# A change to a kernel

A Trainium2 kernel in raw Bass for eight cores. Each change is traced through the code before it is run; then its result is given, and at the end why.

## The inputs

From the reference program:

~~~python
D_MODEL = 2048
BATCH = 8
SEQ = 2048
DEPTH = 1
CHUNK = 64
SUB_CHUNK = 16
N_SUB = CHUNK // SUB_CHUNK
A_HEADS = 8
A_HEAD_DIM = 128
A_WIDTH = A_HEADS * A_HEAD_DIM
B_HEADS = 4
B_KEY_DIM = 128
B_VAL_DIM = 256
B_KEY_WIDTH = B_HEADS * B_KEY_DIM
B_VAL_WIDTH = B_HEADS * B_VAL_DIM
GK_RANK = 16
GATE_LOGIT_NORMALIZER = 16.0
IN_WIDTH = 4 * A_WIDTH + 2 * B_KEY_WIDTH + 2 * B_VAL_WIDTH + GK_RANK + 2 * D_MODEL
FFN_HIDDEN = -(-(8 * D_MODEL) // (3 * 256)) * 256
N_MOD = 6
EPS = 1e-6
kernel_name = "hgrn2_gla_parallel_hybrid_adaln"
def setup_inputs(seed: int = 0) -> dict:
    key = jax.random.key(seed)
    ks = jax.random.split(key, 20)
    D, L = D_MODEL, DEPTH
    def nrm(k, shape, s):
        return jax.random.normal(k, shape, jnp.float32) * s
    return {
        "x": nrm(ks[0], (BATCH, SEQ, D), 1.0),
        "c": nrm(ks[1], (BATCH, D), 1.0),
        "w_ada": nrm(ks[2], (L, D, N_MOD * D), 0.5 * D ** -0.5),
        "b_ada": nrm(ks[3], (L, N_MOD * D), 0.01),
        "norm1_w": 1.0 + nrm(ks[4], (L, D), 0.02),
        "w_in": nrm(ks[5], (L, D, IN_WIDTH), D ** -0.5),
        "w_gk2": nrm(ks[6], (L, GK_RANK, B_KEY_WIDTH), GK_RANK ** -0.5),
        "b_gk2": nrm(ks[7], (L, B_KEY_WIDTH), 0.01),
        "lb_param": nrm(ks[8], (L + 1, A_WIDTH), 0.5),
        "a_norm_w": 1.0 + nrm(ks[9], (L, A_HEAD_DIM), 0.02),
        "b_norm_w": 1.0 + nrm(ks[10], (L, B_VAL_DIM), 0.02),
        "w_up_a": nrm(ks[11], (L, A_WIDTH, D), A_WIDTH ** -0.5),
        "w_up_b": nrm(ks[12], (L, B_VAL_WIDTH, D), B_VAL_WIDTH ** -0.5),
        "w_o": nrm(ks[13], (L, D, D), D ** -0.5),
        "norm2_w": 1.0 + nrm(ks[14], (L, D), 0.02),
        "w_ffn_in": nrm(ks[15], (L, D, 2 * FFN_HIDDEN), D ** -0.5),
        "w_ffn_out": nrm(ks[16], (L, FFN_HIDDEN, D), FFN_HIDDEN ** -0.5),
        "final_norm_w": 1.0 + nrm(ks[17], (D,), 0.02),
    }
~~~

## The kernel

This version passes the check below. Parts that the changes do not touch are left out, as marked.

~~~python
import numpy as np
import concourse.bass as bass
import concourse.mybir as mybir
from concourse.bass_utils import run_bass_kernel_spmd
from contextlib import ExitStack
F32 = mybir.dt.float32
BF16 = mybir.dt.bfloat16
AF = mybir.ActivationFunctionType
ALU = mybir.AluOpType
D = 2048
T = 2048
ST = 1024
NST = T // ST
EPS = 1e-6
UNIT = 512
KB = 1024
NSLOT = 6
GK = 4
MPLAIN = 2
SM_BADA = 0
SM_N1 = 96
SM_N2 = 112
SM_NF = 128
SM_LB0 = 144
SM_LB1 = 152
SM_ANW = 160
SM_BNW = 161
SM_BGK = 163
SM_C = 167
SM_LO = 183
NSM = 184
TABLE = {AF.Tanh: 'S', AF.Silu: 'S', AF.Ln: 'L', AF.Exp: 'L'}
class Tl:
    def __init__(self, base, name, off, ncols, dtype, parts=128, p0=0, keys=None, gran=0):
        self.base, self.name, self.off, self.ncols, self.dtype = base, name, off, ncols, dtype
        self.parts, self.p0, self.fixed, self.gran = parts, p0, keys, gran
        self.esz = 2 if dtype == BF16 else 4
        size = ncols * self.esz
        if name == 'PS':
            ap = base[p0:p0 + parts, :]
            if dtype == BF16:
                ap = ap.bitcast(BF16)
            self.ap = ap[:, off // self.esz:off // self.esz + ncols]
            self.keys = keys
            return
        ap = base[p0:p0 + parts, off // 4:(off + size + 3) // 4]
        if dtype == BF16:
            ap = ap.bitcast(BF16)
        self.ap = ap
        unit = gran or UNIT
        self.keys = keys or tuple((name, unit, u) for u in range(off // unit, (off + size - 1) // unit + 1))
    def cols(self, lo, hi, p0=None, parts=None):
        return Tl(self.base, self.name, self.off + lo * self.esz, hi - lo, self.dtype,
                  self.parts if parts is None else parts, self.p0 if p0 is None else p0, self.fixed, self.gran)
class Key:
    def __init__(self, ap, keys):
        self.ap, self.keys = ap, keys
# ... lines 58 to 60 left out
LAT = {'pe': 0.21, 'act': 0.12, 'dve': 0.10, 'pool': 0.15}
class Graph:
    def __init__(self, nc, es):
        self.nc, self.es = nc, es
        self.eng = {'pe': nc.tensor, 'act': nc.scalar, 'dve': nc.vector, 'pool': nc.gpsimd, 'sp': nc.sync}
        self.ops = []
        self.lastw = {}
        self.readers = {}
        self.K = 0.0
        self.nsem = 0
    def newsem(self, name):
        self.nsem += 1
        return self.es.enter_context(self.nc.semaphore(f"{name}_{self.nsem}"))
    def op(self, eng, fns, reads=(), writes=(), cost=0.2, key=0.0, dsem=None, nbytes=0, table=None, after=(), lag=0.0):
        o = Op()
        o.lag = lag
        o.idx = len(self.ops)
        o.eng, o.cost, o.dsem, o.nbytes, o.table = eng, cost, dsem, nbytes, table
        o.fns = fns if isinstance(fns, (list, tuple)) else [fns]
        o.key = self.K + key + 1e-6 * o.idx
        preds = {}
        for t in reads:
            for k in t.keys:
                w = self.lastw.get(k)
                if w is not None:
                    preds[w] = 2
                if k[0] == 'PS':
                    for r in self.readers.get(k, ()):
                        if self.ops[r].eng != eng:
                            preds.setdefault(r, 1)
        for t in writes:
            for k in t.keys:
                w = self.lastw.get(k)
                if w is not None:
                    preds.setdefault(w, 1)
                for r in self.readers.get(k, ()):
                    preds.setdefault(r, 1)
        for a in after:
            preds.setdefault(a.idx, 1)
        preds.pop(o.idx, None)
        for t in reads:
            for k in t.keys:
                self.readers.setdefault(k, []).append(o.idx)
        for t in writes:
            for k in t.keys:
                self.lastw[k] = o.idx
                self.readers[k] = []
        o.preds = preds
        self.ops.append(o)
        return o
# ... lines 111 to 216 left out
def build_nc(trace=None):
    nc = bass.Bass("TRN2", target_bir_lowering=False)
    def din(name, shape):
        return nc.dram_tensor(name, list(shape), F32, kind="ExternalInput").ap()
# ... lines 221 to 227 left out
    w_ada_d = din("w_ada_l", [64, 128, 2048])
    w_in_d = din("w_in_l", [56, 128, 2048])
# ... lines 230 to 237 left out
    outT = nc.dram_tensor("outT", [16, 128, T], F32, kind="ExternalOutput").ap()
    with ExitStack() as es:
        g = Graph(nc, es)
        SBb = es.enter_context(nc.sbuf_tensor("SB", [128, 207 * KB // 4], F32))
        PSb = [es.enter_context(nc.psum_tensor(f"PS{i}", [128, 512], F32)) for i in range(8)]
        def sb(off, n, dt, parts=128):
            return Tl(SBb, 'SB', off, n, dt, parts)
        def bank(i, dt=F32):
            return Tl(PSb[i], 'PS', 0, 512 if dt == F32 else 1024, dt, keys=(('PS', i),))
        o = 0
        def const(n, dt, gran=0):
            nonlocal o
            t = Tl(SBb, 'SB', o, n, dt, gran=gran)
            if gran:
                t = Tl(SBb, 'SB', o, n, dt, keys=None, gran=gran)
            o += (n * t.esz + 63) // 64 * 64
            return t
# ... lines 255 to 279 left out
        WOF = 16 * KB
        HT = 44 * KB
        MG = 76 * KB
        Y = 108 * KB
        Z = 140 * KB
        def ring(off, n, cols, dt):
            esz = 2 if dt == BF16 else 4
            tiles = [sb(off + i * cols * esz, cols, dt) for i in range(n)]
            st = [0]
            def nxt():
                st[0] += 1
                return tiles[(st[0] - 1) % n]
            return nxt
        hT = [sb(HT + 2 * KB * k, 1024, BF16) for k in range(16)]
# ... lines 294 to 321 left out
        def dbank():
            dpos[0] += 1
            return dring[(dpos[0] - 1) % len(dring)]
        def sbank():
            spos[0] += 1
            return 4 + (spos[0] - 1) % 4
        wsem = [g.newsem("w") for _ in range(NSLOT)]
        wpos = [0]
        def isap(x):
            return isinstance(x, Tl)
        def act(out, in_, func, bias=None, scale=None, key=0.0):
            kw = {}
            if bias is not None:
                kw['bias'] = bias.ap if isap(bias) else bias
            if scale is not None:
                kw['scale'] = scale.ap if isap(scale) else scale
            aps = [x for x in (bias, scale) if isap(x)]
            n = in_.ncols
            cost = 0.19 + n * 0.000833 + 0.09 * len(aps)
            return g.op('act', lambda e: e.activation(out=out.ap, in_=in_.ap, func=func, **kw), reads=[in_] + aps,
                 writes=[out], cost=cost, key=key, table=TABLE.get(func))
        def tt(out, in0, in1, op, key=0.0, in1ap=None, outap=None, in0ap=None):
            return g.op('dve', lambda e: e.tensor_tensor(out=outap if outap is not None else out.ap,
                                                  in0=in0ap if in0ap is not None else in0.ap,
                                                  in1=in1ap if in1ap is not None else in1.ap, op=op),
                 reads=[in0, in1], writes=[out], cost=0.155 + in0.ncols * 0.00104, key=key)
        def padd(out, in0, in1, key=0.0):
            g.op('pool', lambda e: e.tensor_tensor(out=out.ap, in0=in0.ap, in1=in1.ap, op=ALU.add),
                 reads=[in0, in1], writes=[out], cost=0.3 + in0.ncols * 0.0027, key=key)
        def ts(out, in0, s1, s2, op0, op1, key=0.0):
            aps = [x for x in (s1, s2) if isap(x)]
            v1 = s1.ap if isap(s1) else s1
            v2 = s2.ap if isap(s2) else s2
            g.op('dve', lambda e: e.tensor_scalar(out=out.ap, in0=in0.ap, scalar1=v1, scalar2=v2, op0=op0, op1=op1),
                 reads=[in0] + aps, writes=[out], cost=0.16 + in0.ncols * 0.00052 + 0.05 * len(aps), key=key)
        def stt(out, in0, s, in1, op0, op1, key=0.0, accum=None):
            aps = [s] if isap(s) else []
            v = s.ap if isap(s) else s
            kw = {'accum_out': accum.ap} if accum is not None else {}
            return g.op('dve', lambda e: e.scalar_tensor_tensor(out=out.ap, in0=in0.ap, scalar=v, in1=in1.ap, op0=op0, op1=op1, **kw),
                 reads=[in0, in1] + aps, writes=[out] + ([accum] if accum is not None else []),
                 cost=0.2 + in0.ncols * 0.00104 + (0.1 if accum is not None else 0), key=key)
        def copy(out, in_, key=0.0, eng='dve', outap=None, inap=None, n=None):
            n = in_.ncols if n is None else n
            if eng == 'dve':
                f = 0.00052 if in_.name == 'SB' else 0.00104
                g.op('dve', lambda e: e.tensor_copy(out=outap if outap is not None else out.ap,
                                                    in_=inap if inap is not None else in_.ap),
                     reads=[in_], writes=[out], cost=0.155 + n * f, key=key)
            else:
                act(out, in_, AF.Copy, key=key)
        def dma(q, out, in_, sem, reads=(), writes=(), nbytes=0, key=0.0, after=(), lag=0.0):
            oa = out.ap if hasattr(out, 'keys') else out
            ia = in_.ap if hasattr(in_, 'keys') else in_
            return g.op(q, lambda e: e.dma_start(out=oa, in_=ia), reads=list(reads), writes=list(writes), dsem=sem,
                        nbytes=nbytes, cost=0.6, key=key, after=after, lag=lag)
        def memset(t, v):
            g.op('dve', lambda e: e.memset(t.ap, v), writes=[t], cost=0.1 + t.ncols * 0.001)
        def mm(fns, reads, writes, cost, key=0.0):
            g.op('pe', fns, reads=reads, writes=writes, cost=cost, key=key)
        hold = []
        def wload(src, ncols, key=0.0, after=(), lag=0.0):
            i = wpos[0] % NSLOT
            wpos[0] += 1
            t = sb(WOF + i * 4096, ncols, BF16)
            full = sb(WOF + i * 4096, 2048, BF16)
            dma('pool', t, src, wsem[i], writes=[full], nbytes=128 * ncols * 4, key=key - 20.0, after=list(after) + hold, lag=lag)
            return t
        def wpair(t, src, sem, key=0.0):
            dma('pool', t, src, sem, writes=[t], nbytes=512 * t.ncols, key=key - 20.0)
            return t
        def wload2(src, key=0.0, ncols=4096):
            wpos[0] += wpos[0] % 2
            i = wpos[0] % NSLOT
            wpos[0] += 2
            return wpair(sb(WOF + i * 4096, ncols, BF16), src, wsem[i], key)
        def H(t, hf):
            if isinstance(hf, tuple):
                return t.cols(hf[0], hf[0] + hf[1])
            return t.cols(hf * 512, hf * 512 + 512)
        def width(hf):
            return hf[1] if isinstance(hf, tuple) else 512
        def dense_half(w, acts, hf, evac, gk=GK):
            nk = len(acts)
            n = width(hf)
            p = bank(dbank()).cols(0, n)
            for k0 in range(0, nk, gk):
                ks = range(k0, min(nk, k0 + gk))
                fns = [(lambda e, k=k: e.matmul(p.ap, w.ap[:, k * 128:(k + 1) * 128], H(acts[k], hf).ap,
                                                start=(k == 0), stop=(k == nk - 1))) for k in ks]
                mm(fns, [w] + [H(acts[k], hf) for k in ks], [p], 0.000421 * n * len(ks))
                g.K += 0.000421 * n * len(ks)
            evac(hf, p)
        def product(p, w, acts, first, again=False):
            nk = len(acts)
            for k0 in range(0, nk, GK):
                ks = range(k0, min(nk, k0 + GK))
                fns = [(lambda e, k=k: e.matmul(p.ap, w.ap[:, k * 128:(k + 1) * 128], acts[k].ap,
                                                start=(first and k == 0), stop=(k == nk - 1),
                                                skip_group_check=again)) for k in ks]
                mm(fns, [w] + [acts[k] for k in ks], [p], 0.2154 * len(ks))
                g.K += 0.2154 * len(ks)
        def vtt(out, in0, in1, op, reads, writes, n, key=0.0):
            g.op('dve', lambda e: e.tensor_tensor(out=out, in0=in0, in1=in1, op=op), reads=reads, writes=writes,
                 cost=0.16 + n * 0.00052, key=key)
# ... lines 427 to 463 left out
        def rr(t, c):
            return t.ap.rearrange("p (n t) -> p n t", t=c)
# ... lines 466 to 480 left out
            def again():
                for i in range(hk):
                    mid = ev[i].cols(512, 1536)
                    s_ = sums[i].ap.rearrange("p (n c) -> p n c", n=1).broadcast_to([128, 2, 512])
                    vtt(rr(both[i], 512), rr(mid, 512), s_, ALU.add, [mid, sums[i]], [both[i]], 1024, key=-8.0)
            return bs, make, again
        def tt16(out, in0, in1, op, n):
            vtt(out.ap, in0.ap, in1.ap, op, [in0, in1], [out], n, key=-10.0)
        def dense(src, acts, evac, gk=GK, w=None):
            w = w or wload(src, len(acts) * 128)
            for hf in range(2):
                dense_half(w, acts, hf, evac, gk)
# ... lines 493 to 497 left out
        usem = [g.newsem("u") for _ in range(4)]
# ... lines 499 to 513 left out
        for t_ in persA + persB:
            memset(t_, 0.0)
        for t_, c_ in ((cm64, 64), (cm128, 128)):
            memset(t_, 1.0)
            g.op('dve', lambda e, t_=t_, c_=c_: e.memset(t_.ap.rearrange("p (n c) -> p n c", c=c_)[:, :, 0:1], 0.0),
                 writes=[t_], cost=0.1)
        def sm(c0, n=1):
            return smalls.cols(c0, c0 + n)
        tt(lbt, sm(SM_LB0, 8), sm(SM_LB1, 8), ALU.subtract)
        act(lbt, lbt, AF.Tanh, scale=0.5)
        ts(alpha, lbt, 0.25, 0.75, ALU.mult, ALU.add)
# ... lines 525 to 527 left out
        ts(bsc1, sm(SM_BADA + 16, 16), 1.0, None, ALU.add, ALU.bypass)
        def col(t, i):
            return t.cols(i, i + 1)
        def ada_chunk(m, w, key):
            stt(w, w, 1.0, cond, ALU.mult, ALU.mult, accum=col(modr, m), key=key)
        def norm_finish(acc, rs, hf):
            accs = acc if isinstance(acc, list) else [acc]
            p = bank(sbank()).cols(0, width(hf))
            mm([lambda e, n=n, a=a: e.matmul(p.ap, onesD.ap, H(a, hf).ap, start=(n == 0), stop=(n == len(accs) - 1))
                for n, a in enumerate(accs)], [onesD] + [H(a, hf) for a in accs], [p], 0.0018 * width(hf) * len(accs))
            act(H(rs, hf), p, AF.Ln, bias=EPS)
            act(H(rs, hf), H(rs, hf), AF.Exp, scale=-0.5)
        def phaseA_first():
            adar = ring(172 * KB, 8, 2048, BF16)
            asem = [g.newsem("a") for _ in range(8)]
            xall = [sb(Y + 4 * KB * k, 1024, F32) for k in range(16)]
            rs = sb(MG, 1024, F32)
            r_q = ring(MG + 4 * KB, 4, 1024, F32)
            nb = [bank(0), bank(1)]
            xl = [dma('sp', xall[k], xT[k, :, 0:ST], xsem[k], writes=[xall[k]], nbytes=1 << 19, key=-500) for k in range(16)]
            for k in range(16):
                q = r_q()
                act(q, xall[k], AF.Square, key=-300)
                for hf in range(2):
                    mm([lambda e, k=k, hf=hf, q=q: e.matmul(nb[hf].ap, onesD.ap, H(q, hf).ap, start=(k == 0), stop=(k == 15))],
                       [onesD, H(q, hf)], [nb[hf]], 0.87, key=-300)
            for hf in range(2):
                act(H(rs, hf), nb[hf], AF.Ln, bias=EPS, key=-300)
                act(H(rs, hf), H(rs, hf), AF.Exp, scale=-0.5, key=-300)
            ccol = sb(MG + 20 * KB, 16, BF16)
            act(ccol, sm(SM_C, 16), AF.Silu, key=-800)
            ws = []
            banks = [[bank(2 * j + hf) for hf in range(2)] for j in range(3)]
            hts = []
            gate = {1: 8, 2: 11}
            for kc in range(16):
                for i in range(2):
                    m = 16 * (1 - i) + kc
                    n = 2 * kc + i
                    w = adar()
                    dma('pool', w, w_adc_d[m], asem[n % 8], writes=[w], nbytes=1 << 20, key=-400 + n,
                        after=[xl[gate.get(n, 13)]] if 0 < n < 8 else ())
                    if n % 2 and n < 6:
                        ws.append(wload(w_in_d[(8, 0, 24)[n // 2]], 2048, key=-380 + n + 0.5, after=[xl[13]]))
                    p = bank(6 + i)
                    mm([lambda e, p=p, w=w, k=k: e.matmul(p.ap[:, 0:1], w.ap[:, k * 128:(k + 1) * 128], ccol.ap[:, k:k + 1],
                                                          start=(k == 0), stop=(k == 15)) for k in range(16)],
                       [w, ccol], [p], 1.0, key=-400)
                    if i == 0:
                        ts(col(a1, kc), p.cols(0, 1), col(bsc1, kc), sm(SM_N1 + kc), ALU.add, ALU.mult, key=-400)
                    else:
                        tt(col(mod, m), p.cols(0, 1), sm(SM_BADA + m), ALU.add, key=-400)
                for hf in range(2):
                    x = H(xall[kc], hf)
                    tt(x, x, H(rs, hf), ALU.mult, key=-350)
                for hf in range(2):
                    hts.append(act(H(hT[kc], hf), H(xall[kc], hf), AF.Identity, bias=col(mod, kc), scale=col(a1, kc), key=-350))
            for kc in range(16):
                for j in range(3):
                    for hf in range(2):
                        p = banks[j][hf]
                        mm([lambda e, p=p, j=j, hf=hf, kc=kc: e.matmul(p.ap, ws[j].ap[:, kc * 128:(kc + 1) * 128],
                                                                       H(hT[kc], hf).ap, start=(kc == 0), stop=(kc == 15))],
                           [ws[j], H(hT[kc], hf)], [p], 0.2154, key=-100)
            return banks, hts
        def next_squares(s, step):
            k, c = step // 4, step % 4
            x = sb((206, 15)[c % 2] * KB, 256, F32)
            rs = sb(40 * KB, 1024, F32)
            acc = rs.cols(c * 256, c * 256 + 256)
            dma('sp', x, xT[k, :, s * ST + c * 256:s * ST + c * 256 + 256], nsem[c % 2], writes=[x], nbytes=1 << 17, lag=4.0)
            if k:
                act(x, x, AF.Square, key=8)
                tt(acc, acc, x, ALU.add, key=8)
            else:
                act(acc, x, AF.Square, key=8)
            if k == 15 and c % 2:
                norm_finish(rs, rs, c // 2)
        def next_hidden(s, k):
            rs = sb(40 * KB, 1024, F32)
            n = k % 5
            x = sb((188 + 4 * n) * KB if n < 2 else MG + 4 * n * KB, 1024, F32)
            dma('sp', x, xT[k, :, s * ST:s * ST + ST], psem[1 + n], writes=[x], nbytes=1 << 19)
            for hf in range(2):
                tt(H(x, hf), H(x, hf), H(rs, hf), ALU.mult, key=8)
            for hf in range(2):
                act(H(hT[k], hf), H(x, hf), AF.Identity, bias=col(mod, k), scale=col(a1, k), key=8)
        class Hd:
            pass
        def scan(dst, src, mask):
            g.op('dve', lambda e: e.tensor_tensor_scan(out=dst.ap, data0=mask.ap, data1=src.ap, initial=0.0,
                                                       op0=ALU.mult, op1=ALU.add),
                 reads=[mask, src], writes=[dst], cost=1.22)
        def kdec(h, hf, eb, C):
            n = 512 // C
            b0, b1 = H(h.B0, hf), H(h.B1, hf)
            tt(b1, b0, eb, ALU.mult, outap=rr(b1, C), in0ap=rr(b0, C),
               in1ap=rr(eb, C)[:, :, C - 1:C].broadcast_to([128, n, C]))
            e_ = h.ebl.cols(hf * n, hf * n + n)
            copy(e_, eb, outap=e_.ap.rearrange("p (n o) -> p n o", o=1), inap=rr(eb, C)[:, :, C - 1:C], n=n)
        hcount = [0]
        def newhead(ne):
            h = Hd()
            h.B0, h.B1, h.B2, h.B5 = r_B0(), r_B1(), r_B2(), r_B5()
            h.B4 = [r_B4() for _ in range(ne)]
            h.ebl = ebl_t[hcount[0] % 3]
            hcount[0] += 1
            return h
        def vgroup(gi):
            ws = [wload(w_v_d[gi * 4 + i], 2048) for i in range(4)]
            vt = r_v[gi % 2]
            for tb in range(8):
                p = bank(dbank())
                for i in range(4):
                    fns = [(lambda e, i=i, j=j, p=p, tb=tb: e.matmul(p.ap, hT[4 * i + j].ap[:, tb * 128:(tb + 1) * 128],
                                                         ws[i].ap[:, j * 512:(j + 1) * 512],
                                                         start=(i == 0 and j == 0), stop=(i == 3 and j == 3)))
                           for j in range(4)]
                    mm(fns, [ws[i]] + [hT[4 * i + j].cols(tb * 128, tb * 128 + 128) for j in range(4)], [p], 0.2154 * 4)
                    g.K += 0.2154 * 4
                copy(vt.cols(tb * 512, tb * 512 + 512), p)
            return vt
        def frontA(i, h, pre={}):
            ebs = {}
            def ev_f(hf, p):
                th, b, eb, enb = r_th(), r_b(), r_eb(), r_enb()
                act(th, p, AF.Tanh, scale=0.5)
                act(b, th, AF.Ln, bias=col(alpha, i), scale=col(beta, i))
                scan(b, b, cm64)
                act(eb, b, AF.Exp)
                act(enb, b, AF.Exp, scale=-1.0)
                stt(H(h.B0, hf), th, 1.0, enb, ALU.subtract, ALU.mult)
                kdec(h, hf, eb, 64)
                ebs[hf] = eb
            def ev_q(hf, p):
                q = r_sq()
                act(q, p, AF.Silu)
                stt(H(h.B2, hf), q, col(nbeta, i), ebs[hf], ALU.mult, ALU.mult)
            def ev_g(hf, p):
                act(H(h.B4[0], hf), p, AF.Silu)
            for n_, c_, ev in (('f', 8 + i, ev_f), ('q', i, ev_q), ('g', 24 + i, ev_g)):
                if n_ in pre:
                    for hf in range(2):
                        ev(hf, pre[n_][hf])
                else:
                    dense(w_in_d[c_], hT, ev)
        def gk_low(after):
            dma('sp', wgk2, wgk2_d[:, :], csem[7], writes=[wgk2], nbytes=1 << 18, key=-30, after=after)
            dma('pool', wgkl, wgkl_d[:, :], csem[8], writes=[wgkl], nbytes=1 << 18, key=-30, after=after)
            copy(wg_hi, wgk2)
            tt(wg_lo, wgk2, wg_hi, ALU.subtract)
            for hf in range(2):
                p = bank(dbank())
                fns = [(lambda e, k=k, p=p, hf=hf: e.matmul(p.ap[32 * (k % 4):32 * (k % 4) + 32, :], wgkl.ap[:, k * 32:(k + 1) * 32],
                                                H(hT[k], hf).ap, start=(k < 4), stop=(k >= 12),
                                                tile_position=(0, 32 * (k % 4)))) for k in range(16)]
                mm(fns, [wgkl] + [H(t, hf) for t in hT], [p], 1.0)
                copy(gkh, p)
                stt(gkl[hf], gkh, sm(SM_LO), p, ALU.mult, ALU.add)
        def frontB(i, h):
            ebs, enbs = {}, {}
            for hf in range(2):
                p = bank(dbank())
                mm([lambda e, p=p, hf=hf, w_=w_, n_=n_: e.matmul(p.ap, w_.ap[:, i * 128:(i + 1) * 128], gkl[hf].ap,
                                                                 start=(n_ == 0), stop=(n_ == 1))
                    for n_, w_ in enumerate((wg_hi, wg_lo))], [wg_hi, wg_lo, gkl[hf]], [p], 0.43)
                b, eb, enb = r_b(), r_eb(), r_enb()
                act(b, p, AF.Exp, bias=col(nbgk, i), scale=-1.0)
                act(b, b, AF.Ln, bias=1.0)
                scan(b, b, cm128)
                act(eb, b, AF.Exp, scale=-1.0 / 16.0)
                act(enb, b, AF.Exp, scale=1.0 / 16.0)
                ebs[hf], enbs[hf] = eb, enb
            def ev_k(hf, p):
                tt(H(h.B0, hf), p, enbs[hf], ALU.mult)
                kdec(h, hf, ebs[hf], 128)
            def ev_q(hf, p):
                stt(H(h.B2, hf), p, 128.0 ** -0.5, ebs[hf], ALU.mult, ALU.mult)
            dense(w_in_d[36 + i], hT, ev_k)
            dense(w_in_d[32 + i], hT, ev_q)
            for ec in range(2):
                dense(w_in_d[48 + 2 * i + ec], hT, lambda hf, p, ec=ec: act(H(h.B4[ec], hf), p, AF.Silu))
        scount = [0, 0]
        def tail(h, C, dv, vt, vcol, pers, nw, ychunks):
            ne = dv // 128
            nch = 512 // C
            gs = 512 // dv
            ones = onesA if dv == 128 else onesB
            tb = bank(sbank(), BF16)
            fns = [(lambda e, b=b: e.transpose(tb.ap[:, b * 128:(b + 1) * 128], h.B1.ap[:, b * 128:(b + 1) * 128], ident.ap))
                   for b in range(8)]
            mm(fns, [h.B1, ident], [tb], 0.5)
            copy(h.B5, tb, eng='act')
            def stile(c):
                return r_S[(scount[0] + c // gs) % 3].cols((c % gs) * dv, (c % gs) * dv + dv)
            def sbf(c):
                return r_Sbf[(scount[1] + c // gs) % 4].cols((c % gs) * dv, (c % gs) * dv + dv)
            N = 2 * nch
            copy(stile(0), pers)
            for hf in range(2):
                sc = bank(sbank())
                fns = [(lambda e, j=j, b=4 * hf + j, sc=sc: e.matmul(
                    sc.ap[:, j * 128:(j + 1) * 128], h.B0.ap[:, b * 128:(b + 1) * 128],
                    h.B2.ap[:, b * 128:(b + 1) * 128], start=True, stop=True)) for j in range(4)]
                mm(fns, [H(h.B0, hf), H(h.B2, hf)], [sc], 0.25)
                B7 = r_B7()
                mk = m64 if C == 64 else m128
# ... lines 735 to 757 left out
                for ec in range(ne):
# ... lines 759 to 761 left out
                    for j in range(4):
# ... lines 763 to 767 left out
                        for cc in range(128 // C):
                            c = (128 // C) * b + cc
                            fns.append(lambda e, j=j, b=b, cc=cc, p=p, sb_=sbf(c).ap[:, ec * 128:ec * 128 + 128]: e.matmul(
                                p.ap[:, j * 128 + cc * C:j * 128 + cc * C + C], sb_,
                                h.B2.ap[:, b * 128 + cc * C:b * 128 + cc * C + C], start=False, stop=(cc == 128 // C - 1)))
                    mm(fns, [B7, H(h.B2, hf)] + [vt.cols((4 * hf + j) * 512 + vcol, (4 * hf + j) * 512 + vcol + dv) for j in range(4)]
                       + [sbf(nch * hf + k) for k in range(nch)], [p], 0.5)
                nb = bank(sbank())
                qs = []
                for ec in range(ne):
                    q = r_B8()
                    act(q, ob[ec], AF.Square)
                    qs.append(q)
                fns = [(lambda e, ec=ec, nb=nb, qs=qs: e.matmul(nb.ap, ones.ap, qs[ec].ap, start=(ec == 0), stop=(ec == ne - 1)))
                       for ec in range(ne)]
                mm(fns, [ones] + qs, [nb], 0.2154 * ne)
                rs = r_rs()
                act(rs, nb, AF.Ln, bias=EPS)
                act(rs, rs, AF.Exp, scale=-0.5)
                for ec in range(ne):
                    t_ = tt_tiles[ec]
                    stt(t_, ob[ec], sm(nw + ec), rs, ALU.mult, ALU.mult)
                    tt(H(ychunks[ec], hf), t_, H(h.B4[ec], hf), ALU.mult)
            scount[0] += N // gs
            scount[1] += N // gs
        ada_todo = []
        def ada_some(n):
            for _ in range(n):
                if ada_todo:
                    m = ada_todo.pop(0)
                    ada_chunk(m, wload(w_ada_d[m - 32], 2048, lag=5.0), 0.0)
                    blk = m // 16
                    tt(col(mod, m), col(modr, m), sm(SM_BADA + m), ALU.add, key=4.0)
                    if blk == 2:
                        ts(col(gt1h, m - 32), col(mod, m), 0.5, None, ALU.mult, ALU.bypass, key=4.0)
                    if blk == 4:
                        ts(col(a2, m - 64), col(mod, m), 1.0, sm(SM_N2 + m - 64), ALU.add, ALU.mult, key=4.0)
        banks, hts = phaseA_first()
        dma('pool', cst, cst_d[:, :], csem[2], writes=[cst], nbytes=384 * 512, after=hts[20:21])
        hold[:] = hts[26:27]
        ada_todo += list(range(32, 48)) + list(range(64, 80)) + list(range(48, 64)) + list(range(80, 96))
        for s in range(NST):
            tok0 = s * ST
            hs = {}
            vt = None
            for i in range(8):
                if i not in hs:
                    hs[i] = newhead(1)
                    if s == 0 and i == 0:
                        frontA(0, hs[0], {'f': banks[0], 'q': banks[1], 'g': banks[2]})
                        hs[1] = newhead(1)
                        frontA(1, hs[1])
                        hold[:] = []
                    else:
                        frontA(i, hs[i])
                if i % 4 == 0:
                    vt = vgroup(i // 4)
                tail(hs[i], 64, 128, vt, (i % 4) * 128, persA[i], SM_ANW, [yT[i]])
                if s == 0 and i > 1:
                    ada_some(2)
            gk_low(hts[31:] if s == 0 else ())
            for i in range(4):
                h = newhead(2)
                if i % 2 == 0:
                    vt = vgroup(2 + i // 2)
                frontB(i, h)
                tail(h, 128, 256, vt, (i % 2) * 256, persB[i], SM_BNW, [yT[8 + 2 * i], yT[9 + 2 * i]])
                if s == 0:
                    ada_some(3)
            c_tha = ring(172 * KB, 2, 512, F32)
            c_thb = ring(176 * KB, 4, 512, F32)
            c_a = ring(184 * KB, 4, 512, F32)
            c_b = ring(192 * KB, 2, 512, F32)
            c_s = ring(196 * KB, 4, 1024, BF16)
            cst = {}
            m_new = [sb(Z + KB * i, 512, BF16) for i in range(24)]
            m_rights, m_sums, _ = right_sides(hT, m_new[:8], [m_new[8 + 2 * i:10 + 2 * i] for i in range(8)])
            def upload(i, fc, src):
                if fc < MPLAIN:
                    return None
                n = 2 * i + fc % 2
                t = sb(Z + (24 + 2 * n) * KB, 1024, BF16)
                dma('pool', t, src[fc], usem[n], writes=[t], nbytes=1 << 19, key=-20.0)
                return t
            def merge_a(fc):
# ... lines 853 to 855 left out
                def ev_ua(hf, p):
                    pa[hf] = c_a()
                    stt(pa[hf], tha[hf], 1.0, p, ALU.add, ALU.mult)
                def ev_m(c11, c12, c21, c22):
                    tha[0], tha[1], thb[0], thb[1] = c11, c_tha(), c_thb(), c22
                    act(tha[1], c12, AF.Tanh, scale=0.5)
                    act(thb[0], c21, AF.Tanh, scale=0.5)
                    act(c11, c11, AF.Tanh, scale=0.5)
                    act(c22, c22, AF.Tanh, scale=0.5)
                if fc < MPLAIN:
                    for hf in range(2):
                        tha[hf] = c_tha()
                        act(tha[hf], plain(wp, 0, hT, hf), AF.Tanh, scale=0.5)
                    for hf in range(2):
                        thb[hf] = c_thb()
                        act(thb[hf], plain(wp, 1, hT, hf), AF.Tanh, scale=0.5)
                else:
                    if fc == MPLAIN:
                        dring[:] = list(range(8))
                    strassen(wp, 8, m_rights, c_s, c_tha, ev_m, c_thb)
                dense(w_upa_d[fc], yT[0:8], ev_ua, w=upload(0, fc, w_upa_d))
                if fc == MPLAIN - 1:
                    m_sums()
                if s == 0:
                    ada_some(2)
            mops = {}
            def merge_b(fc):
                thb, pa = cst[fc]
                def ev_ub(hf, p):
                    b_ = c_b()
                    stt(b_, thb[hf], 1.0, p, ALU.add, ALU.mult)
                    mops[fc] = tt(H(mg[fc], hf), pa[hf], b_, ALU.add)
                dense(w_upb_d[fc], yT[8:16], ev_ub, w=upload(1, fc, w_upb_d))
            merge_a(0)
            for fc in range(16):
                if fc + 1 < 16:
# ... lines 892 to 898 left out
            def xload(fc):
                dma('sp', xres[fc], xT[fc, :, tok0:tok0 + ST], xsem[fc], writes=[xres[fc]], nbytes=1 << 19, key=-40,
                    after=[mops[4 + fc]] if 5 < fc < 8 else ())
            def proj(fc, hfs, w):
                def ev(hf, p):
                    x = H(xres[fc], hf)
                    stt(x, p, col(gt1h, fc), x, ALU.mult, ALU.add)
                    q = d_q() if fc else H(accD, hf)
                    act(q, x, AF.Square)
                    if fc:
                        tt(H(accD, hf), H(accD, hf), q, ALU.add)
                for hf in hfs:
                    dense_half(w, mg, hf, ev)
            def h2half(hf):
                norm_finish(accD, rsD, hf)
                for fc in range(16):
                    t_ = d_t()
                    tt(t_, H(xres[fc], hf), H(rsD, hf), ALU.mult)
                    act(H(mg[fc], hf), t_, AF.Identity, bias=col(mod, 48 + fc), scale=col(a2, fc))
            for fc in range(16):
                xload(fc)
            for fc in range(10):
                proj(fc, (0, 1), wload(w_o_d[fc], 2048))
            def wextra(i, src):
                t = sb(HT + (24 + 4 * i) * KB, 2048, BF16)
                dma('pool', t, src, psem[6 + i], writes=[t], nbytes=1 << 20, key=-20.0)
                return t
            ws = [wextra(i, w_o_d[10 + i]) for i in range(2)] + [wload(w_o_d[fc], 2048) for fc in range(12, 16)]
            for hf in range(2):
                for i in range(6):
                    proj(10 + i, (hf,), ws[i])
                h2half(hf)
            dring[:] = [0, 1, 2, 3, 4, 5]
            dpos[0] = 0
            spos[0] = 2
            actT = [sb(172 * KB + 2 * KB * j, 1024, BF16) for j in range(12)]
# ... lines 935 to 937 left out
            rights, right_sums, right_again = right_sides(mg, t_new[:8], [t_new[8 + 2 * i:10 + 2 * i] for i in range(8)])
            acc3 = sb(MG + 22 * KB, 1024, F32)
            acc4 = sb(MG, 1024, F32)
            rs3 = sb(MG + 26 * KB, 1024, F32)
            q3 = ring(196 * KB, 4, 512, F32)
            nexta = [0]
            def hidden(j, hf, wp):
                sg = r_t()
                act(sg, plain(wp, 0, mg, hf), AF.Silu)
                tt(H(actT[j], hf), plain(wp, 1, mg, hf), sg, ALU.mult)
            def hidden2(j, wp):
                def evac(c11, c12, c21, c22):
                    sg = r_t()
                    act(sg, c12, AF.Silu)
                    act(c11, c11, AF.Silu)
                    tt(H(actT[j], 0), c21, c11, ALU.mult)
                    tt(H(actT[j], 1), c22, sg, ALU.mult)
                strassen(wp, 8, rights, r_s, r_t, evac)
            def ffn_out(q, fc, hfs, w):
                def ev(hf, p):
                    x = H(xres[fc], hf)
                    stt(x, p, col(mod, 80 + fc), x, ALU.mult, ALU.add)
                    if q == 3 and s + 1 < NST:
                        t_ = q3() if fc else H(acc3, hf)
                        act(t_, x, AF.Square)
                        if fc:
                            tt(H(acc3, hf), H(acc3, hf), t_, ALU.add)
                    elif q == 3:
                        a_ = H((acc3, acc4)[fc % 2], hf)
                        t_ = q3().cols(0, width(hf)) if fc > 1 else a_
                        act(t_, x, AF.Square)
                        act(x, x, AF.Copy, scale=sm(SM_NF + fc), key=2.5)
                        if fc > 1:
                            (padd if fc % 2 else lambda o_, a, b: tt(o_, a, b, ALU.add))(a_, a_, t_)
# ... lines 972 to 975 left out
            def act_sums(i):
                e0, e1, o0, o1 = [H(t, hf) for t in actT[2 * i:2 * i + 2] for hf in range(2)]
                for out, p_, q_ in ((e1, e1, e0), (a_t2[i], o1, e1), (a_t3[i], a_t2[i], e0), (a_t4[i], o0, a_t2[i])):
                    vtt(out.ap, p_.ap, q_.ap, ALU.subtract, [p_, q_], [out], 512)
# ... lines 980 to 991 left out
                def add(x, p, gt):
                    stt(x, p, gt, x, ALU.mult, ALU.add)
# ... lines 994 to 1007 left out
            def final(hf, late):
# ... lines 1009 to 1018 left out
                for f0 in ((4, 12, 0, 8) if n == 512 else (12, 0, 4, 8)):
# ... lines 1020 to 1023 left out
                    g.op('pool' if pl else 'dve',
                         lambda e, base=base, rsb=rsb: e.tensor_tensor(out=base, in0=base, in1=rsb, op=ALU.mult),
                         reads=xs + [H(rs3, hf)], writes=xs, cost=0.155 + 4 * n * (0.0027 if pl else 0.00104), key=late)
                    dma('sp', outT[f0:f0 + 4, :, tok0 + c0:tok0 + c0 + n].rearrange("f p t -> p f t"), base,
                        osm[f0], reads=xs, nbytes=512 * n * 4, key=late)
            for q in range(4):
                nj = 12 if q < 3 else 8
                if q == 3 and s + 1 == NST:
                    wq = []
                    for i, off in enumerate((40, 42, 188, 190, 192, 194, 204)):
                        wq.append(sb(off * KB, 1024, BF16))
                        dma('pool', wq[i], w_fo_d[i], qsem[i], writes=[wq[i]], nbytes=1 << 19, key=10.0 * i)
                if q:
                    right_again()
                for j in range(nj):
                    hc = q * 12 + j
                    if q == 0 and j == 0:
                        wps = [wload2(w_fi_d[0])]
                        wps.append(wpair(sb(HT + 24 * KB, 4096, BF16), w_fi_d[1], psem[6]))
                        wps.append(wload2(w_fi_d[2]))
                        for hf in range(2):
                            for i in range(3):
                                hidden(i, hf, wps[i])
                        right_sums()
                    elif q > 0 or j > 2:
                        hidden2(j, wload2(w_fi_d[hc]))
                    if s == 0 and q == 0:
                        ada_some(2 if j in (1, 4, 6, 8) else 0)
                    if s + 1 < NST and q > 0:
                        for _ in range(3 if q == 2 else 2):
                            if nexta[0] < 64:
                                next_squares(s + 1, nexta[0])
                                nexta[0] += 1
                if q < 3:
                    for i in range(6):
                        act_sums(i)
                    for i in range(8):
                        ffn_out2(i, wload2(w_fp_d[q, i], ncols=3072))
                elif s + 1 < NST:
                    for fc in range(10):
                        ffn_out(q, fc, (0, 1), wload(w_fo_d[fc], 1024))
                        next_hidden(s + 1, fc)
                    for fc in range(10, 16):
                        next_hidden(s + 1, fc)
                    ws = []
                    for i in range(2):
                        ws.append(sb(MG + 4 * i * KB, 1024, BF16))
                        dma('pool', ws[i], w_fo_d[10 + i], qsem[i], writes=[ws[i]], nbytes=1 << 19, key=-20.0)
                    ws += [wload(w_fo_d[fc], 1024) for fc in range(12, 16)]
                    for hf in range(2):
                        for i in range(6):
                            ffn_out(q, 10 + i, (hf,), ws[i])
                        final(hf, 2.0 + 6.0 * hf)
                else:
# ... lines 1078 to 1097 left out
def _colchunks(W):
    K, N = W.shape
    return np.ascontiguousarray(W.reshape(K // 128, 128, N // 128, 128).transpose(2, 1, 0, 3)).reshape(N // 128, 128, (K // 128) * 128)
def _blockpairs(W):
    K, N = W.shape
    A = W.reshape(K // 256, 2, 128, 2, N // 256, 128).transpose(4, 3, 1, 2, 0, 5)
    A = A.reshape(N // 256, 2, 2, 128, K // 2)
    return np.ascontiguousarray(np.stack([A[:, 1, 1], A[:, 0, 1], A[:, 1, 0], A[:, 0, 0]], axis=2)).reshape(N // 256, 128, 2 * K)
def _pcol(v):
    return np.ascontiguousarray(v.reshape(-1, 128).T)
def make_consts():
    ident = np.eye(128, dtype=np.float32)
    j = np.arange(128)[:, None]
    i = np.arange(128)[None, :]
    m64 = ((j // 64 == i // 64) & (j <= i)).astype(np.float32)
    m128 = (j <= i).astype(np.float32)
    return np.concatenate([ident, m64, m128], axis=1)
def prep_inputs(x, c, w_ada, b_ada, norm1_w, w_in, w_gk2, b_gk2, lb_param, a_norm_w, b_norm_w,
# ... lines 1116 to 1124 left out
    wgk2 = np.tile(f(w_gk2)[0], (8, 1))
# ... lines 1126 to 1167 left out
_NC_CACHE = {}
# ... lines 1169 to 1179 left out
~~~

## The check

Each version is built for the chip and then run in the instruction-level simulator with its race detector on. The run must end, and the outputs must be finite and agree with the reference within bounds. A version can fail by a data race, a semaphore race, a deadlock, NaN or inf, wrong values, a read of memory that it has not written, or a refusal by the build. The simulator fills memory that was never written with NaN and refuses most reads of bytes that still belong to an earlier tile. The race detector takes semaphore waits and drains, with what follows from them, as order. Queue order serves between TensorE's matmuls and transposes, except in the row-tile case below; on another engine it does not order a compute instruction's write after an earlier compute instruction's read, whatever the distance. It also counts as data races, when nothing orders them, two engines on one PSUM bank and 32-partition quadrant, reads included; two matmuls from different row tiles of one tiling mode into one bank and quadrant; and two Pool instructions in which different Q7 cores both read or both write the same 16 partitions, the cores being counted from each operand's start partition. A wait on an engine's compute instruction covers its earlier compute instructions. Most reads of SBUF or PSUM bytes last written under another tensor's name are refused, padding included.

## Change 1, to the kernel above

~~~diff
--- before.py
+++ after.py
@@ -17,6 +17,8 @@
 NSLOT = 6
 GK = 4
 MPLAIN = 2
+E1, E2 = 8, 13
+EARLY = ((0, 24), (1, 9), (1, 1), (2, 10), (2, 2), (3, 11), (8, 36), (9, 37), (10, 38), (11, 39))
 SM_BADA = 0
 SM_N1 = 96
 SM_N2 = 112
@@ -380,9 +382,13 @@
         def mm(fns, reads, writes, cost, key=0.0):
             g.op('pe', fns, reads=reads, writes=writes, cost=cost, key=key)
         hold = []
-        def wload(src, ncols, key=0.0, after=(), lag=0.0):
-            i = wpos[0] % NSLOT
-            wpos[0] += 1
+        nslot = [NSLOT]
+        def wload(src, ncols, key=0.0, after=(), lag=0.0, slot=None):
+            i = wpos[0] % nslot[0]
+            if slot is None:
+                wpos[0] += 1
+            else:
+                i = slot
             t = sb(WOF + i * 4096, ncols, BF16)
             full = sb(WOF + i * 4096, 2048, BF16)
             dma('pool', t, src, wsem[i], writes=[full], nbytes=128 * ncols * 4, key=key - 20.0, after=list(after) + hold, lag=lag)
@@ -537,6 +543,15 @@
                 for n, a in enumerate(accs)], [onesD] + [H(a, hf) for a in accs], [p], 0.0018 * width(hf) * len(accs))
             act(H(rs, hf), p, AF.Ln, bias=EPS)
             act(H(rs, hf), H(rs, hf), AF.Exp, scale=-0.5)
+        parts = {}
+        def dense_late(c, ev):
+            w = wload(w_in_d[c, :, E2 * 128:2048], 2048 - E2 * 128)
+            def add(hf, p):
+                part = H(parts[c], hf)
+                tt(part, p, part, ALU.add)
+                ev(hf, part)
+            for hf in range(2):
+                dense_half(w, hT[E2:], hf, add)
         def phaseA_first():
             adar = ring(172 * KB, 8, 2048, BF16)
             asem = [g.newsem("a") for _ in range(8)]
@@ -557,9 +572,49 @@
             ccol = sb(MG + 20 * KB, 16, BF16)
             act(ccol, sm(SM_C, 16), AF.Silu, key=-800)
             ws = []
-            banks = [[bank(2 * j + hf) for hf in range(2)] for j in range(3)]
+            banks = [[bank(2 * j + hf) for hf in range(2)] for j in range(2)]
             hts = []
             gate = {1: 8, 2: 11}
+            half = [sb(WOF + 8 * KB + 2 * KB * i, 1024, BF16) for i in range(8)]
+            hsem = wsem[2:6] + usem
+            ne = [0]
+            ebank = [0]
+            def early_load(i, stage, key):
+                k0, k1 = ((0, E1), (E1, E2))[stage]
+                t = half[ne[0] % 8]
+                dma('pool', t.cols(0, (k1 - k0) * 128), w_in_d[EARLY[i][1], :, k0 * 128:k1 * 128], hsem[ne[0] % 8],
+                    writes=[t], nbytes=(k1 - k0) << 16, key=key)
+                ne[0] += 1
+                return t
+            def early(i, stage, w):
+                k0, k1 = ((0, E1), (E1, E2))[stage]
+                for hf in range(2):
+                    p = bank(4 + ebank[0] % 3)
+                    ebank[0] += 1
+                    for q0 in range(k0, k1, GK):
+                        ks = range(q0, min(k1, q0 + GK))
+                        mm([lambda e, p=p, k=k: e.matmul(p.ap, w.ap[:, (k - k0) * 128:(k - k0 + 1) * 128], H(hT[k], hf).ap,
+                                                         start=(k == k0), stop=(k == k1 - 1)) for k in ks],
+                           [w] + [H(hT[k], hf) for k in ks], [p], 0.2154 * len(ks), key=-95)
+                    part = H(parts[EARLY[i][1]], hf)
+                    if stage:
+                        tt(part, p, part, ALU.add, key=-90)
+                    else:
+                        copy(part, p, key=-90)
+            for i, (h_, c_) in enumerate(EARLY):
+                parts[c_] = sb((MG + 18 * KB + 4 * KB * i) if 0 < i < 3 else Y + 4 * KB * max(0, i - 2), 1024, F32)
+            eload = {}
+            nq = [0]
+            def queue(kc):
+                m = len(EARLY)
+                n_ = {7: 2, 8: 2, 9: 2, 10: 2, 11: 2, 12: 2, 13: 2, 14: 3, 15: 3}.get(kc, 0)
+                for _ in range(n_):
+                    if nq[0] < 2 * m:
+                        st, i = nq[0] // m, nq[0] % m
+                        eload[st, i] = early_load(i, st, -400 + 2 * kc + 1.2 + 0.1 * _)
+                        early_todo.append((i, st, eload[st, i]))
+                        nq[0] += 1
+            early_todo = []
             for kc in range(16):
                 for i in range(2):
                     m = 16 * (1 - i) + kc
@@ -567,9 +622,9 @@
                     w = adar()
                     dma('pool', w, w_adc_d[m], asem[n % 8], writes=[w], nbytes=1 << 20, key=-400 + n,
                         after=[xl[gate.get(n, 13)]] if 0 < n < 8 else ())
-                    if n % 2 and n < 6:
-                        ws.append(wload(w_in_d[(8, 0, 24)[n // 2]], 2048, key=-380 + n + 0.5, after=[xl[13]]))
-                    p = bank(6 + i)
+                    if n < 2:
+                        ws.append(wload(w_in_d[(8, 0)[n]], 2048, key=-380 + 2 * n + 1.5, after=[xl[13]]))
+                    p = bank(7)
                     mm([lambda e, p=p, w=w, k=k: e.matmul(p.ap[:, 0:1], w.ap[:, k * 128:(k + 1) * 128], ccol.ap[:, k:k + 1],
                                                           start=(k == 0), stop=(k == 15)) for k in range(16)],
                        [w, ccol], [p], 1.0, key=-400)
@@ -582,13 +637,16 @@
                     tt(x, x, H(rs, hf), ALU.mult, key=-350)
                 for hf in range(2):
                     hts.append(act(H(hT[kc], hf), H(xall[kc], hf), AF.Identity, bias=col(mod, kc), scale=col(a1, kc), key=-350))
-            for kc in range(16):
-                for j in range(3):
+                for j in range(2):
                     for hf in range(2):
                         p = banks[j][hf]
                         mm([lambda e, p=p, j=j, hf=hf, kc=kc: e.matmul(p.ap, ws[j].ap[:, kc * 128:(kc + 1) * 128],
                                                                        H(hT[kc], hf).ap, start=(kc == 0), stop=(kc == 15))],
                            [ws[j], H(hT[kc], hf)], [p], 0.2154, key=-100)
+                queue(kc)
+                while early_todo and (early_todo[0][1] == 0 or kc >= E2 - 1):
+                    early(*early_todo.pop(0))
+            assert not early_todo and nq[0] == 2 * len(EARLY)
             return banks, hts
         def next_squares(s, step):
             k, c = step // 4, step % 4
@@ -669,6 +727,8 @@
                 if n_ in pre:
                     for hf in range(2):
                         ev(hf, pre[n_][hf])
+                elif c_ in parts:
+                    dense_late(c_, ev)
                 else:
                     dense(w_in_d[c_], hT, ev)
         def gk_low(after):
@@ -703,7 +763,10 @@
                 kdec(h, hf, ebs[hf], 128)
             def ev_q(hf, p):
                 stt(H(h.B2, hf), p, 128.0 ** -0.5, ebs[hf], ALU.mult, ALU.mult)
-            dense(w_in_d[36 + i], hT, ev_k)
+            if 36 + i in parts:
+                dense_late(36 + i, ev_k)
+            else:
+                dense(w_in_d[36 + i], hT, ev_k)
             dense(w_in_d[32 + i], hT, ev_q)
             for ec in range(2):
                 dense(w_in_d[48 + 2 * i + ec], hT, lambda hf, p, ec=ec: act(H(h.B4[ec], hf), p, AF.Silu))
@@ -795,7 +858,7 @@
             for _ in range(n):
                 if ada_todo:
                     m = ada_todo.pop(0)
-                    ada_chunk(m, wload(w_ada_d[m - 32], 2048, lag=5.0), 0.0)
+                    ada_chunk(m, wload(w_ada_d[m - 32], 2048, lag=5.0, slot=5 if nslot[0] == 5 else None), 0.0)
                     blk = m // 16
                     tt(col(mod, m), col(modr, m), sm(SM_BADA + m), ALU.add, key=4.0)
                     if blk == 2:
@@ -803,6 +866,7 @@
                     if blk == 4:
                         ts(col(a2, m - 64), col(mod, m), 1.0, sm(SM_N2 + m - 64), ALU.add, ALU.mult, key=4.0)
         banks, hts = phaseA_first()
+        nslot[0] = 5
         dma('pool', cst, cst_d[:, :], csem[2], writes=[cst], nbytes=384 * 512, after=hts[20:21])
         hold[:] = hts[26:27]
         ada_todo += list(range(32, 48)) + list(range(64, 80)) + list(range(48, 64)) + list(range(80, 96))
@@ -814,7 +878,7 @@
                 if i not in hs:
                     hs[i] = newhead(1)
                     if s == 0 and i == 0:
-                        frontA(0, hs[0], {'f': banks[0], 'q': banks[1], 'g': banks[2]})
+                        frontA(0, hs[0], {'f': banks[0], 'q': banks[1]})
                         hs[1] = newhead(1)
                         frontA(1, hs[1])
                         hold[:] = []
@@ -823,8 +887,8 @@
                 if i % 4 == 0:
                     vt = vgroup(i // 4)
                 tail(hs[i], 64, 128, vt, (i % 4) * 128, persA[i], SM_ANW, [yT[i]])
-                if s == 0 and i > 1:
-                    ada_some(2)
+                if s == 0:
+                    ada_some((0, 0, 0, 1, 2, 2, 2, 2)[i])
             gk_low(hts[31:] if s == 0 else ())
             for i in range(4):
                 h = newhead(2)
@@ -833,7 +897,9 @@
                 frontB(i, h)
                 tail(h, 128, 256, vt, (i % 2) * 256, persB[i], SM_BNW, [yT[8 + 2 * i], yT[9 + 2 * i]])
                 if s == 0:
-                    ada_some(3)
+                    ada_some((4, 4, 3, 0)[i])
+            parts.clear()
+            nslot[0] = NSLOT
             c_tha = ring(172 * KB, 2, 512, F32)
             c_thb = ring(176 * KB, 4, 512, F32)
             c_a = ring(184 * KB, 4, 512, F32)
@@ -876,7 +942,7 @@
                 dense(w_upa_d[fc], yT[0:8], ev_ua, w=upload(0, fc, w_upa_d))
                 if fc == MPLAIN - 1:
                     m_sums()
-                if s == 0:
+                if s == 0 and fc > 1:
                     ada_some(2)
             mops = {}
             def merge_b(fc):
@@ -919,6 +985,8 @@
                 xload(fc)
             for fc in range(10):
                 proj(fc, (0, 1), wload(w_o_d[fc], 2048))
+                if s == 0 and 4 < fc < 8:
+                    ada_some(1)
             def wextra(i, src):
                 t = sb(HT + (24 + 4 * i) * KB, 2048, BF16)
                 dma('pool', t, src, psem[6 + i], writes=[t], nbytes=1 << 20, key=-20.0)
@@ -1048,7 +1116,7 @@
                     elif q > 0 or j > 2:
                         hidden2(j, wload2(w_fi_d[hc]))
                     if s == 0 and q == 0:
-                        ada_some(2 if j in (1, 4, 6, 8) else 0)
+                        ada_some(2 if j in (1, 3, 4, 6, 7, 8, 9) else 0)
                     if s + 1 < NST and q > 0:
                         for _ in range(3 if q == 2 else 2):
                             if nexta[0] < 64:
~~~

### Trace

1. The diff, hunk by hunk.
 - Constants: E1=8, E2=13, and ten EARLY pairs.
 - `wload`: the modulus becomes `nslot[0]`, and `slot=` is optional.
 - `parts` and `dense_late`: a three-K-tile matmul plus an fp32 add.
 - Phase A: two bank pairs instead of three; `half[0..7]` over weight slots 2..5; `hsem = wsem[2:6] + usem`; early products on banks 4..6; `parts` in MG and Y.
 - Ada products: `bank(7)` only, with two `wload` calls instead of three.
 - The f/q matmuls move into the `kc` loop.
 - `frontA` and `frontB` use `dense_late` for chunks in `parts`.
 - `ada_some`: slot 5 while `nslot[0]` is 5; the counts are redistributed.
 - `parts.clear()` and the reset of `nslot` follow the B heads.

2. Queue counts. `n_` gives 2 for kc 7..13 (14 loads), then 3 and 3, so 20 = 2·10.
 - kc=7 loads ne 0,1; kc=11 loads 8,9; kc=12 loads 10,11, the first of stage 1; kc=14 loads 14,15,16; kc=15 loads 17,18,19.
 - Stage 0 runs at once and reads hT[0..7]; hT[7] is recorded earlier in the kc=7 trip.
 - Stage 1 first runs at kc=12 and reads hT[8..12], recorded by then.
 - `assert not early_todo and nq[0] == 2 * len(EARLY)` holds.

3. Shapes. Stage 0 loads 8·128=1024 columns, stage 1 loads 5·128=640, both into a 1024-column tile.
 - Matmul k reads columns `(k - k0) * 128`, at most 640 in stage 1, so stale columns are not read.
 - `dense_late` loads columns 1664..2048, which is 384, and `hT[13:]` has three tiles.
 - The K ranges 0..7, 8..12 and 13..15 cover 16 tiles once.
 - The lambdas bind `p` and `k` as defaults; `w` and `k0` are locals of one call of `early`, so later calls do not change them.

4. Are the half tiles reused safely? ne 8 takes half[0] at kc=11, and the reader of ne 0 was recorded at kc=7. ne 16 takes it at kc=14, after the reader of ne 8. `writes=[t]` names the whole 2 KiB tile, so `self.readers` gives the predecessor.

5. Do `parts` overwrite live x?
 - Chunk 24 (i=0) sits at Y, over xall[0]. Items 3..9 sit at Y+4..Y+28 KiB, over xall[1..7].
 - The copy for i=9 is recorded at kc=11, after xall[7] was read at kc=7. The tracker orders each copy behind those reads.
 - Chunks 9 and 1 sit at MG+22 and MG+26 KiB. rs and r_q end at MG+20 KiB and ccol takes 32 bytes there, so they are clear.

6. Do later tiles overwrite `parts` before use? The definitions of yT and the head rings are left out.
 - If yT is 2 KiB tiles from Y, chunk 10 at Y+4 lies under yT[2],[3] and is consumed in `frontA(2)` before its tail. Chunk 36 at Y+16 lies under yT[8],[9] and is consumed in `frontB(0)`. Chunk 39 lies under yT[14],[15] and is consumed in `frontB(3)`.
 - Chunks 9 and 1, kept out of Y, are used in `frontA(1)`, before `vgroup(0)`.
 - No printed line shows a conflict. The placement cannot be fully proved.

7. PSUM.
 - Banks 0,1 hold the norm sums first. The Ln activations are recorded before the f matmuls, and the `('PS', i)` keys order them.
 - Banks 0..3 each hold one open group over kc, start at 0 and stop at 15. Early groups use banks 4,5,6 and close within one call. Ada uses bank 7, and each product writes after the previous DVE read.
 - No two groups are open in one bank, so the clearing of a whole bank × quadrant by a first matmul, which the Trainium skill's PSUM page describes, harms nothing.

8. Operands. `tt(part, p, part, ALU.add)` has one PSUM input and one SBUF input, and output equals in1 elementwise in fp32. Later `ev(hf, part)` feeds SBUF where PSUM stood: Tanh, Silu, and `tt` with enb. All start at partition 0, so no quadrant mismatch arises.

9. Weight slots. The two phase A `wload` calls take slots 0 and 1, with `ws` filled before the first f/q matmul at kc=0. wpos is then 2. `dense_late(24)` takes slot 2, chunk 9 slot 3, chunk 1 slot 4, chunk 25 slot 0. `full` covers both halves of a slot, so those loads wait for both halves' readers. Ada in slot 5 likewise waits for half[6],[7].

10. Semaphores. half[0] uses wsem[2], but half[1], in slot 2, uses wsem[3]; half[2] and half[3], in slot 3, use wsem[4] and wsem[5]. Can a slot load share a semaphore with an early load still in flight? The Trainium skill's DMA page warns that two in-flight DMAs on one semaphore can satisfy a wait early.
 - Slot 3 load: it waits for the readers of ne 18 and 19; the previous user of wsem[3] is ne 17. The slot 2 load waits for the readers of ne 16 and 17.
 - Slot 4 load: its bytes last held ne 12 and 13, while the last user of wsem[4] is ne 18. Its own predecessors do not cover ne 18.
 - Slot 5: the last user of wsem[5] is ne 19; its bytes held ne 14 and 15.

11. Following step 10. All these loads are issued from the Pool queue. Keys rise as K grows: chunk 24 (slot 2), chunk 9 (slot 3), chunk 1 (slot 4), then ada. Issued in that order, Pool has already waited for the PE readers of ne 16..19, each of which waited for its DMA. The slot 4 and slot 5 increments then cannot mix with the early ones. If slot 4 were issued as soon as the reader of ne 13 ends, wsem[4] would be shared in flight. `schedule` and `emit` are left out, so neither the chosen order nor a same-semaphore wait is visible. This stays the main risk.

12. usem[0..3] serve half[4..7] and later `upload`. The uploads come after all heads, behind PE work that consumed ne 12..15, so the values do not mix.

13. Ada counts. A heads: 1+2+2+2+2=9. B heads: 4+4+3=11, total 20. Merge fc 2..15: 28, total 48. Proj: 3, total 51. Hidden: 7·2=14, which reaches 64.
 - gt1h (first 16) is ready before proj. a2 and mod 48..63 (first 48) are ready before `h2half`. mod 80..95 is ready after j=9 of q=0, before `ffn_out2`.
 - Every column is written before its read.

14. Second token half. `parts.clear()` makes `c_ in parts` false, and `nslot` is 6 again. `wload2` uses NSLOT with tracked byte ranges, so a wpos left by modulus 5 does no harm.

15. Weighing. Coverage, shapes, banks, operand rules and ada order close on printed lines. The riskiest new access is the slot 4 load on wsem[4] beside ne 18. It closes if Pool follows the keys `key=key - 20.0` on a rising K, with the slot 3 load's wait on readers 18 and 19 ahead of it. A scheduler that takes slot 4 early would give a semaphore race. No printed line forces that order, so the forecast is a pass with real doubt.

Verdict before the run: it passes the check (chance of passing: 58 in 100).

### Result

The version failed with a data race.

~~~text
RaceCondition: Single-core race (core 0)
READ(SB) without proper synchronization with prior op WRITE(SB) which is Activation instruction #34, but this READ is only synchronized with Activation instructions through #33.
Prior Instruction I-493 : ACT Activation out=[dt.bfloat16@SB_set+26112:[[105984, 128], [1, 512]]] in=[dt.float32@SB_set+31232:[[52992, 128], [1, 512]], dt.float32@SB_set+3299:[[52992, 128], [1, 1]], dt.float32@SB_set+3395:[[52992, 128], [1, 1]], 0] func=ActivationFunctionType.Identity  update:S[e_act_99]++1
Current Instruction I-505 :  PE Matmult out=[dt.float32@PS4_set:[[512, 128], [1, 512]]] in=[dt.bfloat16@SB_set+26112:[[105984, 128], [1, 512]], dt.bfloat16@SB_set+12672:[[105984, 128], [1, 128]]] start_tensor_calc=False stop_tensor_calc=False tile_size=(128, 128) tile_position=(0, 0)  update:S[e_pe_98]++1
~~~

## Trying a fix

The read is by PE I-505, a matmul of `early`: bank 4, weights at bf16 element 12672, which is byte 25344, column 384 of `half[0]`, so k = 3 of stage 0. Its moving operand at element 26112 is byte 52224, which is `HT` + 7168: the second half of `hT[3]`. Bank 4 belongs to the first trip of `for hf in range(2)`, where `reads` names `H(hT[k], 0)`. The added lambda binds `p=p, k=k` but leaves `hf` free, and it runs at emission, when `hf` is 1. The wait therefore covers Activation through #33, while the second half is written by I-493, Activation #34. The bank 4 product would also hold the wrong tokens. A repair has to fix `hf` when the lambda is made; wider `reads` would leave the values wrong. The other printed deferred matmuls whose bodies name `hf` bind it or take it as a parameter.

~~~diff
--- before.py
+++ after.py
@@ -594,5 +594,5 @@
                     for q0 in range(k0, k1, GK):
                         ks = range(q0, min(k1, q0 + GK))
-                        mm([lambda e, p=p, k=k: e.matmul(p.ap, w.ap[:, (k - k0) * 128:(k - k0 + 1) * 128], H(hT[k], hf).ap,
+                        mm([lambda e, p=p, k=k, hf=hf: e.matmul(p.ap, w.ap[:, (k - k0) * 128:(k - k0 + 1) * 128], H(hT[k], hf).ap,
                                                          start=(k == k0), stop=(k == k1 - 1)) for k in ks],
                            [w] + [H(hT[k], hf) for k in ks], [p], 0.2154 * len(ks), key=-95)
~~~

With `hf` bound, each early matmul reads the half that its `reads` entry names, so the tracked wait matches the access and each partial sum holds its own tokens. No operation, byte range or count changes. Two doubts that this race may have hidden remain: the slot 4 and slot 5 loads share semaphores with early loads of other bytes, and the placement of `parts` under left-out rings is unproved. A pass is the likelier outcome. Chance of passing: 79 in 100.

The patched version failed with a semaphore race.

~~~text
SemaphoreRace: PE (I-1494) waits for semaphore $104 w_5 >= 48, which can be met by Pool (I-1321) (incremented it to 48) and also by Pool (I-1414) (incremented it to 64): on hardware the wait may pass after either.
~~~

### A second try, on top of the first

The first fault is gone; the semaphore race of step 10, which it hid, now shows. `w_5` is likely `wsem[4]`, and the counts fit. `hsem = wsem[2:6] + usem` gives `wsem[4]` to `half[2]`, so ne 2, 10 and 18 raise it to 16, 32 and 48. The next load on it is the slot 4 `wload`, which raises it to 64. That load waits for the readers of `half[4]` and `half[5]`, ne 12 and 13, not for PE I-1494, which waits for 48. It can thus be in flight beside ne 18. Slot 5 stands likewise to `half[3]` and ne 19. Each slot's semaphore has to go to a half of that slot, whose readers the slot load already waits for; the odd halves take `usem`. The `hsem` line is where the mismatch arises.

~~~diff
--- before.py
+++ after.py
@@ -577,5 +577,5 @@
             gate = {1: 8, 2: 11}
             half = [sb(WOF + 8 * KB + 2 * KB * i, 1024, BF16) for i in range(8)]
-            hsem = wsem[2:6] + usem
+            hsem = [wsem[2], usem[0], wsem[3], usem[1], wsem[4], usem[2], wsem[5], usem[3]]
             ne = [0]
             ebank = [0]
~~~

The loads of slots 2 to 5 now share a semaphore only with ne 16, 18, 12 and 14, in their own bytes, and each waits for those readers. The `usem` semaphores last carry ne 17, 19, 13 and 15; slot loads wait for their readers long before `upload` reuses them. Data and counts stay as they were. What remains is the placement of `parts` under left-out tiles, and the left-out scheduler. Chance of passing: 83 in 100.

The patched version passed the check.

The run confirms both patches together; the patched version was not run on a chip. They cure both faults and give up nothing of the change; no run tested the `hsem` line alone. That `w_5` is `wsem[4]` follows from the printed `newsem` and `wsem` lines, if no left-out line calls `newsem` before `wsem` is made. "No operation, byte range or count changes": the `hf` 0 matmuls now read other bytes. "share a semaphore only with": `wsem[2]` also carries ne 0 and 8. "counts stay": `wsem[4]` carries two early loads, formerly three. "Each slot's semaphore has to go to a half of that slot" is too strict: new semaphores for the early loads would order them too. The scheduler and the emitter are left out, so that Pool could take the slot 4 load early rests on the message of the second run.

## Why change 1 failed

A deferred read must stay within the bytes its `reads` declared, since `op` tracks only those; the lambda of `early` left `hf` free, while the old first-product lambdas bound `hf=hf`. For a wait for at least a count, an increment that the wait did not count is safe if ordered after that wait or after the increments it counted; one semaphore per slot gave that before. On a chip the `hf` 0 sums would use wrong tokens, and PE could read half-loaded weights.

The trace in hindsight. The forecast was wrong, and step 3 is where it failed: "The lambdas bind `p` and `k` as defaults; `w` and `k0` are locals of one call of `early`". It left out `hf`, which appears in `H(hT[k], hf).ap` and changes inside the call. Being local to one call protects `w` and `k0`, which never change there, but not a loop variable. The printed code showed this beforehand: the neighbouring f/q matmul writes `j=j, hf=hf, kc=kc`, and `gk_low` writes `k=k, p=p, hf=hf`.

Step 10 found the second fault, and the second run bore it out. Step 11 kept it as the main risk, but steps 11 and 15 leaned on the order of the keys for a pass. A key is a priority and declares no wait. The patched version needs no such argument, since each slot's load waits for the readers of its own two halves, and its semaphore now serves one of them. Step 15 also counted coverage and shapes as closed, which the free `hf` of step 3 left open.

To carry over. When a change adds deferred lambdas inside a loop, list every free name in each body, and check that each one that later changes is bound as a default or passed in as a parameter, so that the emitted operand matches the declared `reads`. When loads share a semaphore, find a declared order that puts each later increment after the wait that did not count it, or after the increments that this wait counts; do not rely on the keys.
